# Two-layer trunk with HGRN, dilated attention, pooling and gated FFN

A Trainium2 kernel in Tile, and a series of changes to it. Each change is traced through the code, then its result is given.

Each of two layers projects the 256 tokens into an HGRN branch, a dilated attention branch and a pooling branch, merges them through gates, and then runs layer norm, a per-layer embedding gate and a gated FFN. Weights arrive in `chunks` of 8 KiB per partition; `split_chunk` turns each into a rounded `whi` and a remainder `wlo`, and `mm3` adds three matmuls per product into PSUM. Between weight chunks `step_end` calls `background`, which emits pieces of the generators `hgrn_task`, `attn_task` and `pool_task` from the first two entries of `tasks`, up to a budget of 3000. SBUF tiles come from tagged pools: "w" has seven slots, "m" four, "h" ten, and PSUM is divided into four "g" and four "t" banks. The framework derives the waits between tile accesses from the recorded reads and writes of each tile and gives out the slots of a tag in code order.

## The inputs

The reference program's inputs, by name, type and shape:

~~~text
x: float32 [1, 256, 1024]
p: float32 [2, 1, 256, 256]
w_in: float32 [2, 1024, 13824]
pool_w: float32 [2, 4, 256, 256]
pool_scale: float32 [2, 1024]
w_branch_a: float32 [2, 1024, 1024]
w_branch_b: float32 [2, 512, 1024]
w_branch_c: float32 [2, 1024, 1024]
hgrn_lb_logits: float32 [2, 2048]
hgrn_norm_w: float32 [2, 1024]
w_out: float32 [2, 1024, 1024]
ln1_g: float32 [2, 1024]
ln1_b: float32 [2, 1024]
w_ffn_gate: float32 [2, 1024, 2816]
w_ffn_up: float32 [2, 1024, 2816]
w_ffn_down: float32 [2, 2816, 1024]
w_ple_proj: float32 [2, 256, 1024]
w_ple_gate: float32 [2, 1024, 1024]
ln2_g: float32 [2, 1024]
ln2_b: float32 [2, 1024]
~~~

## The kernel

This version passes the check below.

~~~python
from contextlib import ExitStack
import concourse.bass as bass
import concourse.tile as tile
from concourse import mybir
from concourse._compat import with_exitstack
F32 = mybir.dt.float32
F32R = mybir.dt.float32r
I32 = mybir.dt.int32
AF = mybir.ActivationFunctionType
ALU = mybir.AluOpType
AX = mybir.AxisListType
P = 128
D = 1024
S = 256
KD = D // P
DEPTH = 2
ALPHA = (2 * DEPTH) ** 0.25
LN_EPS = 1e-5
RMS_EPS = 1e-6
FFN = 2816
NF = FFN // P
HEADS = 12
DH_SCALE = 128.0 ** -0.5
C_A, C_QA, C_KA, C_VA, C_QH, C_IH, C_FF, C_FB, C_GH, C_GATE = (
    0, 1024, 2560, 4096, 5632, 6656, 7680, 8704, 9728, 10752)
K_ID = 0
K_DIST = K_ID + P
K_MASK = K_DIST + 1024
K_TRIF = K_MASK + 544
K_TRIB = K_TRIF + 64
K_EDGE = K_TRIB + 64
K_END = K_EDGE + 4 * 16
def slope(h):
    return 2.0 ** (-8.0 * (h + 1) / HEADS)
def constants():
    import numpy as np
    c = np.zeros((P, K_END), np.float32)
    c[:, K_ID:K_ID + P] = np.eye(P, dtype=np.float32)
    tok = np.zeros(S, np.int64)
    for t in range(S):
        tok[(t % 2) * 128 + t // 2] = t
    rat = slope(4) / slope(0)
    dist = np.full((P, 2, 512), 1e30, np.float64)
    for qt in range(2):
        q = tok[qt * P:(qt + 1) * P][:, None]
        k = tok[None, :]
        off = np.abs(q - k)
        dist[:, qt, 0:256] = np.where(off <= 64, off, 1e30)
        k = tok[qt * P:(qt + 1) * P][None, :]
        off = np.abs(q - k)
        dist[:, qt, 256:384] = np.where((off % 4 == 0) & (off <= 256), off * rat, 1e30)
        dist[:, qt, 384:512] = np.where((off % 16 == 0) & (off <= 1024), off * rat * rat, 1e30)
    c[:, K_DIST:K_DIST + 1024] = dist.reshape(P, 1024)
    c[:, K_MASK:K_MASK + 544:32] = 1.0
    row = (np.arange(P) % 64)[:, None]
    col = np.arange(64)[None, :]
    c[:, K_TRIF:K_TRIF + 64] = row <= col
    c[:, K_TRIB:K_TRIB + 64] = row >= col
    for g in range(4):
        w = 2 << g
        h = w // 2
        for t in range(h):
            c[:, K_EDGE + 16 * g + t] = w / (t + h)
        for i, t in enumerate(range(S - h + 1, S)):
            c[:, K_EDGE + 16 * g + 8 + i] = w / (S - t + h)
    return c
@with_exitstack
def trunk(ctx: ExitStack, tc: tile.TileContext, x, p, w_in, pool_w, pool_scale, w_branch_a,
          w_branch_b, w_branch_c, hgrn_lb_logits, hgrn_norm_w, w_out, ln1_g, ln1_b, w_ffn_gate,
          w_ffn_up, w_ffn_down, w_ple_proj, w_ple_gate, ln2_g, ln2_b, consts, out):
    nc = tc.nc
    V, A, PE, G = nc.vector, nc.scalar, nc.tensor, nc.gpsimd
    cst = ctx.enter_context(tc.tile_pool(name="cst", bufs=1))
    sl = ctx.enter_context(tc.tile_pool(name="sl", bufs=1))
    wp = ctx.enter_context(tc.tile_pool(name="wp", bufs=3))
    tp = ctx.enter_context(tc.tile_pool(name="tp", bufs=1))
    sm = ctx.enter_context(tc.tile_pool(name="sm", bufs=4))
    psg = ctx.enter_context(tc.tile_pool(name="psg", bufs=4, space=bass.MemoryType.PSUM))
    pst = ctx.enter_context(tc.tile_pool(name="pst", bufs=4, space=bass.MemoryType.PSUM))
    def slot(tag, shape, dt=F32):
        return sl.tile(shape, dt, tag=tag, name=tag)
    def work(shape, dt=F32):
        return tp.tile(shape, dt, tag="w", bufs=7, name="w")
    def misc(shape, dt=F32):
        return tp.tile(shape, dt, tag="m", bufs=4, name="m")
    def half2k(shape, dt=F32):
        return tp.tile(shape, dt, tag="h", bufs=10, name="h")
    def small(shape, tag):
        return sm.tile(shape, F32, tag=tag, name=tag)
    def gbank():
        return psg.tile([P, 512], F32, tag="g", name="g")
    def tbank():
        return pst.tile([P, 512], F32, tag="t", name="t")
    def f(ap):
        return ap.bitcast(F32)
    xt = slot("x", [P, 2, D])
    nc.scalar.dma_start(out=xt[:, 0, :], in_=x[0, 0:P, :])
    nc.scalar.dma_start(out=xt[:, 1, :], in_=x[0, P:S, :])
    kc = cst.tile([P, K_END], F32, name="kc")
    nc.gpsimd.dma_start(out=kc, in_=consts)
    ident = kc[:, K_ID:K_ID + P]
    rows = tp.tile([64, P], F32, tag="h", bufs=10, name="rows")
    for i, src in enumerate((pool_scale, hgrn_norm_w)):
        nc.gpsimd.dma_start(out=rows[16 * i:16 * i + 16, :], in_=src.rearrange("l (k p) -> (l k) p", p=P))
    nc.gpsimd.dma_start(out=rows[32:64, :], in_=hgrn_lb_logits.rearrange("l (k p) -> (l k) p", p=P))
    psc = tbank()
    PE.transpose(psc[:, 0:64], rows, ident[0:64, 0:64])
    vec = cst.tile([P, 64], F32, name="vec")
    V.tensor_copy(out=vec, in_=psc[:, 0:64])
    lbm = cst.tile([P, 16], F32, name="lbm")
    lbe = cst.tile([P, 2, 16], F32, name="lbe")
    lbd = cst.tile([P, 16], F32, name="lbd")
    lb = cst.tile([P, 16], F32, name="lb")
    omlb = cst.tile([P, 16], F32, name="omlb")
    mhalf = cst.tile([P, 1], F32, name="mhalf")
    V.memset(mhalf, -0.5)
    V.tensor_tensor(out=lbm, in0=vec[:, 32:48], in1=vec[:, 48:64], op=ALU.max)
    for l in range(2):
        V.tensor_tensor(out=lbe[:, l, :], in0=vec[:, 32 + 16 * l:48 + 16 * l], in1=lbm, op=ALU.subtract)
    A.activation(out=lbe, in_=lbe, func=AF.Exp)
    V.tensor_tensor(out=lbd, in0=lbe[:, 0, :], in1=lbe[:, 1, :], op=ALU.add)
    V.reciprocal(out=lbd, in_=lbd)
    for l in range(2):
        V.tensor_tensor(out=lbe[:, l, :], in0=lbe[:, l, :], in1=lbd, op=ALU.mult)
    V.tensor_tensor(out=lb, in0=lbe[:, 0, :], in1=lbe[:, 1, :], op=ALU.add)
    V.tensor_tensor(out=lb, in0=lb, in1=lbe[:, 0, :], op=ALU.subtract)
    V.tensor_scalar(out=omlb, in0=lb, scalar1=-1.0, scalar2=1.0, op0=ALU.mult, op1=ALU.add)
    attF = cst.tile([P, 4, 64], F32, name="attF")
    attB = cst.tile([P, 4, 64], F32, name="attB")
    G.memset(attF, 0.0)
    G.memset(attB, 0.0)
    chunks = []
    def cols(w, c0):
        chunks.append((w[:, c0:c0 + 256].rearrange("(k p) c -> p k c", p=P), 8))
    def blk(w, r0, c0):
        chunks.append((w[r0:r0 + 512, c0:c0 + 512].rearrange("(k p) c -> p k c", p=P), 4))
    def rws(w, r0):
        chunks.append((w[r0:r0 + 256, :].rearrange("(k p) c -> p k c", p=P), 2))
    for l in range(DEPTH):
        for c0 in (C_IH, C_IH + 512, C_GH, C_GH + 512):
            blk(w_in[l], 0, c0)
            blk(w_in[l], 512, c0)
        for hp in range(4):
            for c0 in (C_QH, C_FF, C_FB):
                cols(w_in[l], c0 + 256 * hp)
        for c0 in (C_VA, C_VA + 512, C_VA + 1024):
            blk(w_in[l], 0, c0)
            blk(w_in[l], 512, c0)
        for jp in range(2):
            for c0 in (C_QA, C_KA):
                for g in range(3):
                    cols(w_in[l], c0 + 512 * g + 256 * jp)
        for g in range(4):
            cols(w_in[l], C_A + 256 * g)
        for c in range(4):
            cols(w_in[l], C_GATE + 2048 + 256 * c)
            cols(w_branch_c[l], 256 * c)
        chunks.append((pool_w[l].rearrange("g (k p) c -> p (g k) c", p=P), 8))
        for c in range(2):
            blk(w_branch_b[l], 0, 512 * c)
            cols(w_in[l], C_GATE + 1024 + 512 * c)
            cols(w_in[l], C_GATE + 1024 + 512 * c + 256)
        for c in range(4):
            cols(w_in[l], C_GATE + 256 * c)
            cols(w_branch_a[l], 256 * c)
        for c in range(4):
            rws(w_out[l], 256 * c)
        rws(w_ple_proj[l], 0)
        for c in range(2):
            blk(w_ple_gate[l], 0, 512 * c)
            blk(w_ple_gate[l], 512, 512 * c)
        for c in range(NF // 2):
            cols(w_ffn_gate[l], 256 * c)
            cols(w_ffn_up[l], 256 * c)
        for c in range(NF // 2):
            rws(w_ffn_down[l], 256 * c)
    NCH = len(chunks)
    raw, split = {}, {}
    pos = {"dma": 0, "split": 0, "use": 0}
    def dma_chunk():
        i = pos["dma"]
        if i >= NCH:
            return
        src, k = chunks[i]
        t = wp.tile([P, k, 2048 // k], F32, tag="raw", name="raw")
        nc.sync.dma_start(out=t, in_=src)
        raw[i] = t
        pos["dma"] += 1
    def split_chunk():
        i = pos["split"]
        if i >= NCH:
            return
        k = chunks[i][1]
        t = raw.pop(i)
        hi = wp.tile([P, k, 2048 // k], F32R, tag="whi", name="whi")
        lo = wp.tile([P, k, 2048 // k], F32R, tag="wlo", name="wlo")
        A.activation(out=hi, in_=t, func=AF.Copy)
        V.tensor_tensor(out=lo, in0=t, in1=f(hi), op=ALU.subtract)
        split[i] = (hi, lo)
        pos["split"] += 1
        dma_chunk()
    def use_chunk():
        i = pos["use"]
        pos["use"] += 1
        return split.pop(i)
    tasks = []
    busy = []
    def background(budget=3000, width=2):
        slept = set()
        while budget > 0:
            act = [t for t in tasks[:width] if id(t) not in slept]
            if not act:
                return
            t = act[0]
            try:
                c = next(t)
                if c is None:
                    slept.add(id(t))
                else:
                    budget -= c
            except StopIteration:
                tasks.remove(t)
    def drain():
        while tasks:
            background(10 ** 9)
    def step_end():
        split_chunk()
        background()
    for _ in range(3):
        dma_chunk()
    def mm3(ps, a, b, first, last):
        (ah, al), (bh, bl) = a, b
        PE.matmul(ps, lhsT=ah, rhs=bh, start=first, stop=False)
        PE.matmul(ps, lhsT=ah, rhs=bl, start=False, stop=False)
        PE.matmul(ps, lhsT=al, rhs=bh, start=False, stop=last)
    def gemm_cols(w, act, ps, nk=8, m0=0, nm=2):
        for m in range(nm):
            for k in range(nk):
                ms = slice((m0 + m) * P, (m0 + m + 1) * P)
                mm3(ps[:, m * S:(m + 1) * S], (w[0][:, k, ms], w[1][:, k, ms]),
                    act(k), k == 0, k == nk - 1)
    def xk(k):
        return xh[:, k, :], xl[:, k, :]
    def xtok(k, t):
        return xh[:, k, t * P:(t + 1) * P], xl[:, k, t * P:(t + 1) * P]
    def xperm(k, t):
        return xh[:, k, t:S:2], xl[:, k, t:S:2]
    def gemm_tok(ws, act, evac):
        for t in range(2):
            ps = gbank()
            for k in range(KD):
                w = ws[k // 4]
                mm3(ps, act(k, t), (w[0][:, k % 4, :], w[1][:, k % 4, :]), k == 0, k == KD - 1)
            evac(t, ps)
    def tok_block(act, evac):
        ws = [use_chunk(), use_chunk()]
        gemm_tok(ws, act, evac)
        step_end()
        step_end()
    def split_to(hi, lo, src, scale=None):
        if scale is None:
            A.activation(out=hi, in_=src, func=AF.Copy)
            V.tensor_tensor(out=lo, in0=src, in1=f(hi), op=ALU.subtract)
        else:
            A.activation(out=hi, in_=src, func=AF.Copy, scale=scale)
            V.scalar_tensor_tensor(out=lo, in0=src, scalar=scale, in1=f(hi), op0=ALU.mult, op1=ALU.subtract)
    def rsqrt(out, v, n):
        y = small([P, n], "rs_y")
        G.tensor_tensor(out=y, in0=v, in1=mhalf.to_broadcast([P, n]) if n > 1 else mhalf, op=ALU.pow)
        t = small([P, n], "rs_t")
        V.tensor_tensor(out=t, in0=y, in1=y, op=ALU.mult)
        V.tensor_tensor(out=t, in0=t, in1=v, op=ALU.mult)
        V.tensor_scalar(out=t, in0=t, scalar1=-0.5, scalar2=1.5, op0=ALU.mult, op1=ALU.add)
        V.tensor_tensor(out=out, in0=t, in1=y, op=ALU.mult)
    def transpose_x(t, hf):
        ps = tbank()
        for k in range(4):
            PE.transpose(ps[:, k * P:(k + 1) * P], xt[:, t, (4 * hf + k) * P:(4 * hf + k + 1) * P], ident)
        v = ps.rearrange("p (k t) -> p k t", t=P)
        split_to(xh[:, 4 * hf:4 * hf + 4, t * P:(t + 1) * P],
                 xl[:, 4 * hf:4 * hf + 4, t * P:(t + 1) * P], v)
    def layer_norm(t, gb, ress, then):
        st = small([P, 2, 6], "ln_st")
        for hf, (base, scale, ps) in enumerate(ress):
            dst = xt[:, t, 512 * hf:512 * hf + 512]
            if scale is None:
                V.tensor_tensor(out=dst, in0=base, in1=ps, op=ALU.add)
            else:
                V.scalar_tensor_tensor(out=dst, in0=base, scalar=scale, in1=ps, op0=ALU.mult, op1=ALU.add)
            V.bn_stats(out=st[:, hf, :], in_=dst)
        mv = small([P, 2], "ln_mv")
        V.bn_aggr(out=mv, in_=st)
        ve = small([P, 1], "ln_ve")
        V.tensor_scalar(out=ve, in0=mv[:, 1:2], scalar1=LN_EPS, scalar2=None, op0=ALU.add)
        r = small([P, 1], "ln_r")
        rsqrt(r, ve, 1)
        for hf in range(2):
            cs = slice(512 * hf, 512 * hf + 512)
            V.scalar_tensor_tensor(out=xt[:, t, cs], in0=xt[:, t, cs], scalar=mv[:, 0:1], in1=gb[:, 0, cs],
                                   op0=ALU.subtract, op1=ALU.mult)
            V.scalar_tensor_tensor(out=xt[:, t, cs], in0=xt[:, t, cs], scalar=r, in1=gb[:, 1, cs],
                                   op0=ALU.mult, op1=ALU.add)
            then(t, hf)
    def load_gb(tag, g, b):
        t = slot(tag, [P, 2, D])
        nc.scalar.dma_start(out=t[:, 0, :], in_=g[None, :].to_broadcast([P, D]))
        nc.scalar.dma_start(out=t[:, 1, :], in_=b[None, :].to_broadcast([P, D]))
        return t
    def hgrn_task(l, hp, q, ff, kf, fb, kb, vt, gt, oh, ol):
        F, B = attF, attB
        while busy:
            yield None
        busy.append(hp)
        dg = None
        smask = kc[:, K_MASK:K_MASK + 512]
        emask = kc[:, K_MASK + 1:K_MASK + 513]
        def c32(a):
            return a.rearrange("p (h b c u) -> p (h b) c u", h=2, c=2, u=32)
        def c4(a):
            return a.rearrange("p (h b c u) -> p h b c u", h=2, c=2, u=32)
        for d in range(2):
            fwd = d == 0
            e, la = (0, 1) if fwd else (1, 0)
            ft, kt = (ff, kf) if fwd else (fb, kb)
            f0 = ft[:, 1:513]
            Ct, Rt, inv = work([P, 512]), work([P, 512]), work([P, 512])
            if fwd:
                V.tensor_tensor_scan(out=Ct, data0=smask, data1=f0, initial=0.0, op0=ALU.max, op1=ALU.mult)
                yield 600
                V.tensor_tensor_scan(out=Rt[:, ::-1], data0=ft[:, 2:514][:, ::-1], data1=emask[:, ::-1],
                                     initial=0.0, op0=ALU.mult, op1=ALU.max)
            else:
                V.tensor_tensor_scan(out=Ct[:, ::-1], data0=emask[:, ::-1], data1=f0[:, ::-1],
                                     initial=0.0, op0=ALU.max, op1=ALU.mult)
                yield 600
                V.tensor_tensor_scan(out=Rt, data0=ft[:, 0:512], data1=smask, initial=0.0,
                                     op0=ALU.mult, op1=ALU.max)
            yield 600
            C, R, I, q3, k3 = c32(Ct), c32(Rt), c32(inv), c32(q), c32(kt)
            V.reciprocal(out=I[:, :, e, :], in_=R[:, :, e, :])
            yield 1670
            V.reciprocal(out=I[:, :, la, :], in_=C[:, :, la, :])
            yield 1670
            QI, KI = work([P, 512]), work([P, 512])
            q2, k2 = c32(QI), c32(KI)
            V.tensor_tensor(out=q2[:, :, e, :], in0=q3[:, :, e, :], in1=I[:, :, e, :], op=ALU.mult)
            V.tensor_tensor(out=q2[:, :, la, :], in0=q3[:, :, la, :], in1=C[:, :, la, :], op=ALU.mult)
            yield 660
            V.tensor_tensor(out=k2[:, :, e, :], in0=k3[:, :, e, :], in1=R[:, :, e, :], op=ALU.mult)
            V.tensor_tensor(out=k2[:, :, la, :], in0=k3[:, :, la, :], in1=I[:, :, la, :], op=ALU.mult)
            yield 660
            u = 31 if fwd else 0
            tot = c4(Ct)[:, :, :, :, u:u + 1]
            QL = work([P, 2, 5, 64])
            KL = work([P, 2, 5, 64])
            qb = range(1, 4) if fwd else range(0, 3)
            kb_ = range(0, 3) if fwd else range(1, 4)
            for L, blks, src, intra, own, far, fac in (
                    (QL, qb, q, QI, e, la, Ct), (KL, kb_, kt, KI, la, e, Rt)):
                for h in range(2):
                    b0 = blks[0]
                    cs = slice(h * S + 64 * b0, h * S + 64 * b0 + 192)
                    dst = L[:, h, 0:5:2, :].rearrange("p b (c u) -> p b c u", u=32)
                    def v(a):
                        return a[:, cs].rearrange("p (b c u) -> p b c u", c=2, u=32)
                    V.tensor_tensor(out=dst[:, :, own, :], in0=v(src)[:, :, own, :],
                                    in1=v(fac)[:, :, own, :], op=ALU.mult)
                    V.tensor_tensor(out=dst[:, :, far, :], in0=v(intra)[:, :, far, :],
                                    in1=tot[:, h, b0:b0 + 3, own, :].to_broadcast([P, 3, 32]), op=ALU.mult)
                    yield 400
            t64 = small([P, 2, 4, 1], "t64")
            V.tensor_tensor(out=t64, in0=tot[:, :, :, 0, :], in1=tot[:, :, :, 1, :], op=ALU.mult)
            for L, lo_side, sc in ((QL, not fwd, 2 if fwd else 1), (KL, fwd, 1 if fwd else 2)):
                s_pos, d_pos = (0, 1) if lo_side else (4, 3)
                V.tensor_tensor(out=L[:, :, d_pos, :], in0=L[:, :, s_pos, :],
                                in1=t64[:, :, sc, :].to_broadcast([P, 2, 64]), op=ALU.mult)
            yield 500
            yield None
            if dg is None:
                dg = tbank()
            for h in range(2):
                for b in range(4):
                    cs = slice(h * S + 64 * b, h * S + 64 * b + 64)
                    po, co = 64 * (b % 2), d * S + (2 * h + b // 2) * 64
                    PE.matmul(dg[po:po + 64, co:co + 64], lhsT=KI[:, cs], rhs=QI[:, cs], start=True, stop=True)
            if d == 0:
                cr, lg = tbank(), tbank()
            for h in range(2):
                for t in range(2):
                    po = 0 if fwd else 64
                    co = (2 * h + t) * 64
                    PE.matmul(cr[po:po + 64, co:co + 64], lhsT=KL[:, h, 4 * t, :], rhs=QL[:, h, 4 * t, :],
                              start=True, stop=True)
                qp = QL[:, h, 2:4, :] if fwd else QL[:, h, 1:3, :]
                kp = KL[:, h, 1:3, :] if fwd else KL[:, h, 2:4, :]
                co = (2 * h + d) * P
                PE.matmul(lg[:, co:co + P], lhsT=kp.rearrange("p b u -> p (b u)"),
                          rhs=qp.rearrange("p b u -> p (b u)"), start=True, stop=True)
            if d == 1:
                busy.clear()
            yield None
        for d, t, k in ((0, F, K_TRIF), (1, B, K_TRIB)):
            V.copy_predicated(out=t, mask=kc[:, k:k + 64].bitcast(I32)[:, None, :].to_broadcast([P, 4, 64]),
                              data=dg[:, d * S:(d + 1) * S].rearrange("p (g c) -> p g c", c=64))
            yield 330
        at = misc([P, 4, P])
        al = misc([P, 4, P])
        for hf in range(2):
            r = slice(64 * hf, 64 * hf + 64)
            A.activation(out=at[r, :, 64 * (1 - hf):64 * (1 - hf) + 64],
                         in_=cr[r, 0:256].rearrange("p (g c) -> p g c", c=64), func=AF.Copy)
            V.tensor_tensor(out=at[r, :, 64 * hf:64 * hf + 64], in0=F[r], in1=B[r], op=ALU.add)
        A.activation(out=al, in_=lg.rearrange("p (g c) -> p g c", c=P), func=AF.Copy)
        yield 660
        yield None
        po = tbank()
        for t in range(2):
            for h in range(2):
                hs = slice((2 * hp + h) * P, (2 * hp + h + 1) * P)
                o = po[:, (2 * t + h) * P:(2 * t + h + 1) * P]
                PE.matmul(o, lhsT=at[:, 2 * h + t, :], rhs=vt[:, t, hs], start=True, stop=False)
                PE.matmul(o, lhsT=al[:, 2 * h + 1 - t, :], rhs=vt[:, 1 - t, hs], start=False, stop=True)
        yield None
        ms = small([P, 4], "ms")
        sq = misc([P, 512])
        for i in range(4):
            A.activation(out=sq[:, i * P:(i + 1) * P], in_=po[:, i * P:(i + 1) * P], func=AF.Square,
                         accum_out=ms[:, i:i + 1])
        V.tensor_scalar(out=ms, in0=ms, scalar1=1.0 / P, scalar2=RMS_EPS, op0=ALU.mult, op1=ALU.add)
        r = small([P, 4], "rms")
        rsqrt(r, ms, 4)
        yield 700
        for t in range(2):
            for h in range(2):
                hs = slice((2 * hp + h) * P, (2 * hp + h + 1) * P)
                i = 2 * t + h
                V.scalar_tensor_tensor(out=gt[:, t, hs], in0=po[:, i * P:(i + 1) * P], scalar=r[:, i:i + 1],
                                       in1=gt[:, t, hs], op0=ALU.mult, op1=ALU.mult)
            yield 400
        yield None
        pt = tbank()
        for h in range(2):
            hs = slice((2 * hp + h) * P, (2 * hp + h + 1) * P)
            for t in range(2):
                PE.transpose(pt[:, h * S + t * P:h * S + (t + 1) * P], gt[:, t, hs], ident)
        yield None
        for h in range(2):
            k = 2 * hp + h
            nw = vec[:, 16 + 8 * l + k:17 + 8 * l + k]
            split_to(oh[:, k, :], ol[:, k, :], pt[:, h * S:(h + 1) * S], nw)
            yield 330
    def attn_task(j, qs, ks, va, vb, ob):
        hh = j % 2
        sj = slope(j)
        po = None
        for t in range(2):
            ts_ = slice(hh * S + t * P, hh * S + (t + 1) * P)
            ps = tbank()
            PE.matmul(ps[:, 0:256], lhsT=qs[0][:, ts_], rhs=ks[0][:, hh * S:(hh + 1) * S], start=True, stop=True)
            PE.matmul(ps[:, 256:384], lhsT=qs[1][:, ts_], rhs=ks[1][:, ts_], start=True, stop=True)
            PE.matmul(ps[:, 384:512], lhsT=qs[2][:, ts_], rhs=ks[2][:, ts_], start=True, stop=True)
            yield None
            sc = misc([P, 512])
            mx = small([P, 1], "mx")
            V.tensor_tensor_reduce(out=sc, in0=ps, in1=kc[:, K_DIST + 512 * t:K_DIST + 512 * t + 512],
                                   scale=sj, scalar=-3.0e38, op0=ALU.subtract, op1=ALU.max, accum_out=mx)
            nm = small([P, 1], "nm")
            V.tensor_scalar(out=nm, in0=mx, scalar1=-1.0, scalar2=None, op0=ALU.mult)
            den = small([P, 1], "den")
            A.activation(out=sc, in_=sc, func=AF.Exp, bias=nm, accum_out=den)
            yield 900
            rd = small([P, 1], "rd")
            V.reciprocal(out=rd, in_=den)
            V.tensor_scalar(out=sc, in0=sc, scalar1=rd, scalar2=None, op0=ALU.mult)
            yield 500
            yield None
            pp = tbank()
            for i in range(4):
                PE.transpose(pp[:, i * P:(i + 1) * P], sc[:, i * P:(i + 1) * P], ident)
            pt = misc([P, 512])
            A.activation(out=pt, in_=pp, func=AF.Copy)
            yield None
            if po is None:
                po = tbank()
            o = po[:, t * P:(t + 1) * P]
            js = slice(j * P, (j + 1) * P)
            PE.matmul(o, lhsT=va[:, 0, js], rhs=pt[:, 0:P], start=True, stop=False)
            PE.matmul(o, lhsT=va[:, 1, js], rhs=pt[:, P:2 * P], start=False, stop=False)
            PE.matmul(o, lhsT=va[:, t, 512 + j * P:512 + (j + 1) * P], rhs=pt[:, 2 * P:3 * P], start=False, stop=False)
            PE.matmul(o, lhsT=vb[:, t, js], rhs=pt[:, 3 * P:4 * P], start=False, stop=True)
        yield None
        src = po[:, 0:S].rearrange("p (r i) -> p r i", r=2)
        def nat(a):
            return a.rearrange("p (i r) -> p r i", r=2)
        split_to(nat(ob[:, 0, j, :]), nat(ob[:, 1, j, :]), src)
        yield 330
    def pool_task(g, a, mix):
        while busy:
            yield None
        busy.append(g)
        w = 2 << g
        h = w // 2
        cur = a
        lo = 0
        n = 272
        for s in range(g + 1):
            nxt = work([P, 2, 272])
            sh = 1 if s == 0 else 1 << (s - 1)
            l2 = lo + sh
            r2 = n if s == 0 else n - sh
            right = 0 if s == 0 else sh
            V.tensor_tensor(out=nxt[:, :, l2:r2], in0=cur[:, :, l2 - sh:r2 - sh],
                            in1=cur[:, :, l2 + right:r2 + right], op=ALU.add)
            cur, lo, n = nxt, l2, r2
            yield 620
        ed = kc[:, K_EDGE + 16 * g:K_EDGE + 16 * g + 16]
        V.tensor_tensor(out=cur[:, :, 8:8 + h], in0=cur[:, :, 8:8 + h],
                        in1=ed[:, None, 0:h].to_broadcast([P, 2, h]), op=ALU.mult)
        if h > 1:
            V.tensor_tensor(out=cur[:, :, 265 - h:264], in0=cur[:, :, 265 - h:264],
                            in1=ed[:, None, 8:7 + h].to_broadcast([P, 2, h - 1]), op=ALU.mult)
        V.scalar_tensor_tensor(out=a[:, :, 8:264], in0=cur[:, :, 8:264], scalar=1.0 / w, in1=a[:, :, 8:264],
                               op0=ALU.mult, op1=ALU.subtract)
        busy.clear()
        yield 850
        mh, ml = half2k([P, 2, S], F32R), half2k([P, 2, S], F32R)
        split_to(mh, ml, a[:, :, 8:264])
        mix[g] = (mh, ml)
        yield 600
    xh, xl = slot("xh", [P, KD, S], F32R), slot("xl", [P, KD, S], F32R)
    for t in range(2):
        for hf in range(2):
            transpose_x(t, hf)
    for _ in range(3):
        split_chunk()
    for l in range(DEPTH):
        vt = slot("s4", [P, 2, D])
        gt = slot("s5", [P, 2, D])
        for hf in range(2):
            def ev(t, ps):
                A.activation(out=vt[:, t, 512 * hf:512 * hf + 512], in_=ps, func=AF.Copy)
            tok_block(xtok, ev)
        for hf in range(2):
            def ev(t, ps):
                s = misc([P, 512])
                A.activation(out=s, in_=ps, func=AF.Sigmoid)
                V.tensor_tensor(out=gt[:, t, 512 * hf:512 * hf + 512], in0=ps, in1=s, op=ALU.mult)
            tok_block(xtok, ev)
        oh, ol = slot("sa", [P, KD, S], F32R), slot("sb", [P, KD, S], F32R)
        for hp in range(4):
            q = half2k([P, 512])
            ps = gbank()
            gemm_cols(use_chunk(), xk, ps)
            A.activation(out=q, in_=ps, func=AF.Sigmoid)
            V.tensor_tensor(out=q, in0=q, in1=ps, op=ALU.mult)
            step_end()
            fk = []
            for d in range(2):
                ft, kt = half2k([P, 514]), half2k([P, 512])
                V.memset(ft[:, 0:514:513], 1.0)
                ps = gbank()
                gemm_cols(use_chunk(), xk, ps)
                A.activation(out=ft[:, 1:513], in_=ps, func=AF.Sigmoid)
                A.activation(out=kt, in_=ps, func=AF.Sigmoid, scale=-1.0)
                if l > 0:
                    for h in range(2):
                        i = 8 * d + 2 * hp + h
                        V.tensor_scalar(out=ft[:, 1 + h * S:1 + (h + 1) * S], in0=ft[:, 1 + h * S:1 + (h + 1) * S],
                                        scalar1=omlb[:, i:i + 1], scalar2=lb[:, i:i + 1], op0=ALU.mult, op1=ALU.add)
                        V.tensor_scalar(out=kt[:, h * S:(h + 1) * S], in0=kt[:, h * S:(h + 1) * S],
                                        scalar1=omlb[:, i:i + 1], scalar2=None, op0=ALU.mult)
                fk += [ft, kt]
                if d == 1:
                    tasks.append(hgrn_task(l, hp, q, *fk, vt, gt, oh, ol))
                step_end()
        va = slot("s6", [P, 2, D])
        vb = slot("s7", [P, 2, 512])
        for c in range(3):
            def ev(t, ps):
                dst = va[:, t, 512 * c:512 * c + 512] if c < 2 else vb[:, t, :]
                A.activation(out=dst, in_=ps, func=AF.Copy)
            tok_block(xperm, ev)
        ob = slot("s8", [P, 2, 4, S], F32R)
        for jp in range(2):
            qk = []
            for i in range(6):
                ps = gbank()
                gemm_cols(use_chunk(), xk, ps)
                t = half2k([P, 512])
                for h in range(2):
                    A.activation(out=t[:, h * S:(h + 1) * S].rearrange("p (r i) -> p r i", r=2),
                                 in_=ps[:, h * S:(h + 1) * S].rearrange("p (i r) -> p r i", r=2),
                                 func=AF.Copy, scale=DH_SCALE / slope(2 * jp + h) if i < 3 else 1.0)
                qk.append(t)
                if i == 5:
                    for h in range(2):
                        tasks.append(attn_task(2 * jp + h, qk[0:3], qk[3:6], va, vb, ob))
                step_end()
        mix = {}
        for g in range(4):
            ps = gbank()
            gemm_cols(use_chunk(), xk, ps)
            a = half2k([P, 2, 272])
            V.memset(a[:, :, 0:8], 0.0)
            V.memset(a[:, :, 264:272], 0.0)
            A.activation(out=a[:, :, 8:264], in_=ps.rearrange("p (m t) -> p m t", t=S), func=AF.Copy)
            tasks.append(pool_task(g, a, mix))
            step_end()
        drain()
        mg = slot("s4", [P, KD, S])
        def gate(ps):
            s = misc([P, 512])
            A.activation(out=s, in_=ps, func=AF.Tanh, scale=0.5)
            return s
        def merge(s, y, c, first):
            dst = mg[:, 2 * c:2 * c + 2, :].rearrange("p m t -> p (m t)")
            if first:
                V.scalar_tensor_tensor(out=dst, in0=s, scalar=1.0, in1=y, op0=ALU.add, op1=ALU.mult)
            else:
                V.scalar_tensor_tensor(out=s, in0=s, scalar=1.0, in1=y, op0=ALU.add, op1=ALU.mult)
                V.tensor_tensor(out=dst, in0=dst, in1=s, op=ALU.add)
        for c in range(4):
            ps = gbank()
            gemm_cols(use_chunk(), xk, ps)
            s = gate(ps)
            step_end()
            ps = gbank()
            gemm_cols(use_chunk(), lambda k: (oh[:, k, :], ol[:, k, :]), ps)
            merge(s, ps, c, True)
            step_end()
        ph, pl_ = slot("s6", [P, KD, S], F32R), slot("s5", [P, KD, S], F32R)
        w = use_chunk()
        for g in range(4):
            ps = gbank()
            mh, ml = mix[g]
            for m in range(2):
                for k in range(2):
                    ms = slice(m * P, (m + 1) * P)
                    mm3(ps[:, m * S:(m + 1) * S], (w[0][:, 2 * g + k, ms], w[1][:, 2 * g + k, ms]),
                        (mh[:, k, :], ml[:, k, :]), k == 0, k == 1)
                i = 2 * g + m
                split_to(ph[:, i, :], pl_[:, i, :], ps[:, m * S:(m + 1) * S], vec[:, 8 * l + i:8 * l + i + 1])
        step_end()
        for c in range(2):
            pb = [gbank(), gbank()]
            w = use_chunk()
            for i in range(2):
                gemm_cols(w, lambda k: (ob[:, 0, k, :], ob[:, 1, k, :]), pb[i], nk=4, m0=2 * i)
            step_end()
            for i in range(2):
                ps = gbank()
                gemm_cols(use_chunk(), xk, ps)
                merge(gate(ps), pb[i], 2 * c + i, False)
                step_end()
        mh, ml = None, None
        for c in range(4):
            ps = gbank()
            gemm_cols(use_chunk(), xk, ps)
            s = gate(ps)
            step_end()
            ps = gbank()
            gemm_cols(use_chunk(), lambda k: (ph[:, k, :], pl_[:, k, :]), ps)
            merge(s, ps, c, False)
            if mh is None:
                mh, ml = slot("sa", [P, KD, S], F32R), slot("sb", [P, KD, S], F32R)
            ks = slice(2 * c, 2 * c + 2)
            A.activation(out=mh[:, ks, :], in_=mg[:, ks, :], func=AF.Copy, scale=0.5)
            V.scalar_tensor_tensor(out=ml[:, ks, :], in0=mg[:, ks, :], scalar=0.5, in1=f(mh[:, ks, :]),
                                   op0=ALU.mult, op1=ALU.subtract)
            step_end()
        pT = half2k([P, 2, S])
        nc.scalar.dma_start(out=pT, in_=p[l, 0].rearrange("(t p) c -> p t c", p=P))
        tph, tpl = half2k([P, 2, S], F32R), half2k([P, 2, S], F32R)
        ps = tbank()
        for k in range(2):
            for t in range(2):
                PE.transpose(ps[:, k * S + t * P:k * S + (t + 1) * P], pT[:, t, k * P:(k + 1) * P], ident)
        split_to(tph.rearrange("p k t -> p (k t)"), tpl.rearrange("p k t -> p (k t)"), ps)
        gb = load_gb("s5", ln1_g[l], ln1_b[l])
        def rows_gemm(n, late, act, base):
            banks = [[gbank(), gbank()], [gbank(), gbank()]]
            held = []
            def part(i, w, t):
                for k in range(2):
                    for hf in range(2):
                        cs = slice(512 * hf, 512 * hf + 512)
                        mm3(banks[t][hf], act(2 * i + k, t), (w[0][:, k, cs], w[1][:, k, cs]),
                            i == 0 and k == 0, i == n - 1 and k == 1)
            for i in range(n):
                w = use_chunk()
                if i < n - late:
                    part(i, w, 0)
                    part(i, w, 1)
                    step_end()
                else:
                    held.append((i, w))
            for t in range(2):
                for i, w in held:
                    part(i, w, t)
                    if t == 1:
                        step_end()
                base(t, banks[t])
        xh, xl = slot("xh", [P, KD, S], F32R), slot("xl", [P, KD, S], F32R)
        def ln1(t, b):
            layer_norm(t, gb, [(xt[:, t, 512 * hf:512 * hf + 512], ALPHA, b[hf]) for hf in range(2)], transpose_x)
        rows_gemm(4, 2, lambda k, t: (mh[:, k, t * P:(t + 1) * P], ml[:, k, t * P:(t + 1) * P]), ln1)
        pl2 = slot("s6", [P, 2, D])
        w = use_chunk()
        for t in range(2):
            for hf in range(2):
                ps = gbank()
                cs = slice(512 * hf, 512 * hf + 512)
                for k in range(2):
                    tk = slice(t * P, (t + 1) * P)
                    mm3(ps, (tph[:, k, tk], tpl[:, k, tk]), (w[0][:, k, cs], w[1][:, k, cs]), k == 0, k == 1)
                A.activation(out=pl2[:, t, cs], in_=ps, func=AF.Copy, scale=0.5)
        step_end()
        for hf in range(2):
            cs = slice(512 * hf, 512 * hf + 512)
            def ev(t, ps):
                s = gate(ps)
                V.scalar_tensor_tensor(out=s, in0=s, scalar=1.0, in1=pl2[:, t, cs], op0=ALU.add, op1=ALU.mult)
                V.scalar_tensor_tensor(out=xt[:, t, cs], in0=xt[:, t, cs], scalar=ALPHA, in1=s,
                                       op0=ALU.mult, op1=ALU.add)
            tok_block(xtok, ev)
        hs = [slot(tag, [P, 2, 4, S], F32R) for tag in ("sa", "sb", "s4", "s5", "s8")]
        hs.append(slot("s7", [P, 2, 2, S], F32R))
        for c in range(NF // 2):
            pg, pu = gbank(), gbank()
            gemm_cols(use_chunk(), xk, pg)
            s = misc([P, 2, S])
            A.activation(out=s, in_=pg.rearrange("p (m t) -> p m t", t=S), func=AF.Silu)
            step_end()
            gemm_cols(use_chunk(), xk, pu)
            V.tensor_tensor(out=s, in0=s, in1=pu.rearrange("p (m t) -> p m t", t=S), op=ALU.mult)
            i = 2 * (c % 2)
            split_to(hs[c // 2][:, 0, i:i + 2, :], hs[c // 2][:, 1, i:i + 2, :], s)
            step_end()
        gb = load_gb("s6", ln2_g[l], ln2_b[l])
        xh, xl = slot("xh", [P, KD, S], F32R), slot("xl", [P, KD, S], F32R)
        last = l == DEPTH - 1
        def store(t, hf):
            cs = slice(512 * hf, 512 * hf + 512)
            nc.sync.dma_start(out=out[0, t * P:(t + 1) * P, cs], in_=xt[:, t, cs])
        def ln2(t, b):
            layer_norm(t, gb, [(xt[:, t, 512 * hf:512 * hf + 512], None, b[hf]) for hf in range(2)],
                       store if last else transpose_x)
        def hact(k, t):
            a = hs[k // 4]
            tk = slice(t * P, (t + 1) * P)
            return a[:, 0, k % 4, tk], a[:, 1, k % 4, tk]
        rows_gemm(NF // 2, 3, hact, ln2)
_INS = ['x', 'p', 'w_in', 'pool_w', 'pool_scale', 'w_branch_a', 'w_branch_b', 'w_branch_c',
        'hgrn_lb_logits', 'hgrn_norm_w', 'w_out', 'ln1_g', 'ln1_b', 'w_ffn_gate', 'w_ffn_up',
        'w_ffn_down', 'w_ple_proj', 'w_ple_gate', 'ln2_g', 'ln2_b']
_OUTS = [((1, S, D), 'float32')]
def kernel(**inputs):
    import numpy as _np
    import concourse.bacc as _bacc
    import concourse.tile as _tile
    from concourse import mybir as _mybir
    from concourse.bass_utils import run_bass_kernel_spmd as _run
    nc = _bacc.Bacc("TRN2", target_bir_lowering=False, num_devices=1)
    arrays, args = {}, []
    given = {name: inputs[name] for name in _INS}
    given["consts"] = constants()
    for name, a in given.items():
        a = _np.ascontiguousarray(a)
        arrays[f"in_{name}_dram"] = a
        args.append(nc.dram_tensor(f"in_{name}_dram", a.shape, _mybir.dt.from_np(a.dtype), kind="ExternalInput").ap())
    for i, (shape, dtype) in enumerate(_OUTS):
        dt = _mybir.dt.from_np(_np.dtype(dtype))
        args.append(nc.dram_tensor(f"out_{i}_dram", shape, dt, kind="ExternalOutput").ap())
    with _tile.TileContext(nc) as tc:
        trunk(tc, *args)
    r = _run(nc, [arrays], core_ids=[0])
    got = tuple(r.results[0][f"out_{i}_dram"] for i in range(len(_OUTS)))
    return got[0]
~~~

## The check

Each version is built for the chip and then run in the instruction-level simulator with its race detector on. The run must end, and the outputs must be finite and agree with the reference within bounds. A version can fail by a data race (a PSUM bank conflict among them), a semaphore race, a deadlock, NaN or inf, wrong values, a read of memory that it has not written, or a refusal by the build. The simulator fills memory that was never written with NaN and refuses most reads of bytes that still belong to an earlier tile. Tile gives a tile its slot at its first write; tiles of one tag take their slots in the order in which the code first writes them, while other ready work may be reordered; a deadlock over slots is found when the kernel is built.

## Change 1, to the kernel above

~~~diff
--- before.py
+++ after.py
@@ -125,10 +125,10 @@
     V.tensor_tensor(out=lb, in0=lbe[:, 0, :], in1=lbe[:, 1, :], op=ALU.add)
     V.tensor_tensor(out=lb, in0=lb, in1=lbe[:, 0, :], op=ALU.subtract)
     V.tensor_scalar(out=omlb, in0=lb, scalar1=-1.0, scalar2=1.0, op0=ALU.mult, op1=ALU.add)
-    attF = cst.tile([P, 4, 64], F32, name="attF")
-    attB = cst.tile([P, 4, 64], F32, name="attB")
-    G.memset(attF, 0.0)
-    G.memset(attB, 0.0)
+    attF = [cst.tile([P, 4, 64], F32, name=f"attF{i}") for i in range(2)]
+    attB = [cst.tile([P, 4, 64], F32, name=f"attB{i}") for i in range(2)]
+    for t in attF + attB:
+        G.memset(t, 0.0)
     chunks = []
     def cols(w, c0):
         chunks.append((w[:, c0:c0 + 256].rearrange("(k p) c -> p k c", p=P), 8))
@@ -307,7 +307,7 @@
         nc.scalar.dma_start(out=t[:, 1, :], in_=b[None, :].to_broadcast([P, D]))
         return t
     def hgrn_task(l, hp, q, ff, kf, fb, kb, vt, gt, oh, ol):
-        F, B = attF, attB
+        F, B = attF[hp % 2], attB[hp % 2]
         while busy:
             yield None
         busy.append(hp)
~~~

The change replaces the single `attF` and `attB` tiles with two of each, all cleared by `G.memset`, and lets `hgrn_task` pick a pair by `hp % 2`. Two things are to be checked: whether each of the four tiles named in the comprehensions has its own slot in the `bufs=1` pool `cst`, and whether tasks sharing a pair finish reading `F` and `B` before the next `copy_predicated` writes them.

`cst` has `bufs=1`, and the names from f"attF{i}" and f"attB{i}" are four tags, so each tile owns a slot of 4 × 64 × 4 = 1,024 bytes. Tasks 0 and 2 share a pair. Task 0, served first in `tasks[:2]`, ends before task 2 enters, so its `F[r]` and `B[r]` reads precede task 2's `copy_predicated`, and the tracked accesses keep that order. Neither place breaks.

The byte count decides. With tiles padded to 32 bytes, `cst` takes 7,552 for `kc`, 672 for the small tiles and 4,096 for the four: 12,320. `sl` takes nine 8 KiB tags and `s7`, 77,824. `wp` takes 3 × 24 KiB, 73,728. `tp` takes 7 × 2,560 + 4 × 2,048 + 10 × 2,176 = 47,872. The sum is 211,744.

The Trainium skill's "SBUF — State Buffer" puts the usable space at about 208 KiB, or 212,992 bytes, which leaves at most about 1,248. `sm`, the last SBUF pool, needs four slots of twelve 32-byte tags and one of 64: 1,792. It cannot be placed, so the build refuses.

Verdict: the build refuses it.

Result: the version was refused by the build.

~~~text
ValueError: Not enough space for pool "sm" with 1.75 kb per partition, max_allocated=0 in MemoryType.SB. There was 1.0625 kb per partition left
  Pool allocated at kernel.py:77
  line 775, in kernel: trunk(tc, *args)
~~~

## Change 2, to the kernel above

~~~diff
--- before.py
+++ after.py
@@ -495,9 +495,6 @@
         split_to(nat(ob[:, 0, j, :]), nat(ob[:, 1, j, :]), src)
         yield 330
     def pool_task(g, a, mix):
-        while busy:
-            yield None
-        busy.append(g)
         w = 2 << g
         h = w // 2
         cur = a
@@ -521,7 +518,6 @@
                             in1=ed[:, None, 8:7 + h].to_broadcast([P, 2, h - 1]), op=ALU.mult)
         V.scalar_tensor_tensor(out=a[:, :, 8:264], in0=cur[:, :, 8:264], scalar=1.0 / w, in1=a[:, :, 8:264],
                                op0=ALU.mult, op1=ALU.subtract)
-        busy.clear()
         yield 850
         mh, ml = half2k([P, 2, S], F32R), half2k([P, 2, S], F32R)
         split_to(mh, ml, a[:, :, 8:264])
@@ -542,7 +538,7 @@
             tok_block(xtok, ev)
         for hf in range(2):
             def ev(t, ps):
-                s = misc([P, 512])
+                s = work([P, 512])
                 A.activation(out=s, in_=ps, func=AF.Sigmoid)
                 V.tensor_tensor(out=gt[:, t, 512 * hf:512 * hf + 512], in0=ps, in1=s, op=ALU.mult)
             tok_block(xtok, ev)
~~~

The change removes the `busy` lock from `pool_task` and moves the sigmoid tile `s` of the `gt` block from tag "m" to tag "w". Two things are to be checked: whether the `nxt` tiles of two interleaved `pool_task` generators always get one of the seven "w" slots without awaiting a reader later in the code, and whether earlier "w" tiles are released when `s` is first written.

`background` steps `act[0]`, the first unslept task of `tasks[:2]`, and only `yield None` makes a task sleep. Without the lock `pool_task` yields only 620, 850 and 600, so a second `pool_task` behind it gets no step before it returns. One task keeps two "w" tiles live, `cur` and `nxt`. Four `attn_task` entries stand between it and the last `hgrn_task`. Each of them sleeps seven times, and the second task of the window advances only after the first has slept. Once first, that `hgrn_task` sleeps at most eight times, so it is gone before the second `attn_task` ends. `attn_task` writes no "w" tile, so two of seven slots are in use.

`s` is written by `A.activation` and read on the next line, one live tile at a time. In layer 0 no "w" tile is older. In layer 1 `drain()` has already emitted every reader of the earlier ones, and `tasks` is empty during these `tok_block` calls. Each `s` of 2,048 bytes therefore finds a free slot of 2,560.

Verdict: it passes the check.

Result: the version passed the check.

## Change 3, on top of change 2

~~~diff
--- before.py
+++ after.py
@@ -489,9 +489,9 @@
             PE.matmul(o, lhsT=va[:, t, 512 + j * P:512 + (j + 1) * P], rhs=pt[:, 2 * P:3 * P], start=False, stop=False)
             PE.matmul(o, lhsT=vb[:, t, js], rhs=pt[:, 3 * P:4 * P], start=False, stop=True)
         yield None
-        src = po[:, 0:S].rearrange("p (r i) -> p r i", r=2)
+        src = po[:, 0:S].rearrange("p (a b c) -> p a b c", a=4, b=4)
         def nat(a):
-            return a.rearrange("p (i r) -> p r i", r=2)
+            return a.rearrange("p (c b a) -> p a b c", a=4, b=4)
         split_to(nat(ob[:, 0, j, :]), nat(ob[:, 1, j, :]), src)
         yield 330
     def pool_task(g, a, mix):
@@ -538,7 +538,7 @@
             tok_block(xtok, ev)
         for hf in range(2):
             def ev(t, ps):
-                s = work([P, 512])
+                s = misc([P, 512])
                 A.activation(out=s, in_=ps, func=AF.Sigmoid)
                 V.tensor_tensor(out=gt[:, t, 512 * hf:512 * hf + 512], in0=ps, in1=s, op=ALU.mult)
             tok_block(xtok, ev)
~~~

The change rewrites the views `src` and `nat` at the end of `attn_task` with a four-by-four factoring and returns the `gt` block's `s` to tag "m". Two things are to be checked: whether `nat` sends each column of `po` to the token that the query layout and `tok` assign to that column, and whether `s` always finds a free slot among the four of tag "m".

The query tiles copy `"p (i r) -> p r i"` into `"p (r i) -> p r i"` with r = 2, so column 128r + i of a head is token 2i + r. `tok[(t % 2) * 128 + t // 2] = t` states the same order for `K_DIST`. `po` inherits it, because `o = po[:, t * P:(t + 1) * P]` takes query half t. The new `src` reads column 64a + 16b + c, and the new `nat` writes it to token 16c + 4b + a. Column 1 holds token 2 and lands at token 16; column 64 holds token 128 and lands at token 1. The map is a permutation, so `ob` is fully written and finite, but it carries other tokens' attention.

In the `gt` block `tasks` is empty and `s` is read on the line after its write, so one of the four "m" slots is in use. That place holds.

`ob[:, 0, k, :]` and `ob[:, 1, k, :]` feed the `w_branch_b` product. `merge` adds that product into `mg` beside gates in natural token order, so in both layers the branch reaches the wrong tokens.

Verdict: it gives wrong values.

Result: the version gave wrong values.

~~~text
output 0 (1, 256, 1024): relative error 5.248e-02 (under 2e-2 is asked for); farthest at (0, 18, 973): -1.2557064294815063 for -1.5409705638885498
~~~

## Change 4, to the kernel above

~~~diff
--- before.py
+++ after.py
@@ -422,7 +422,7 @@
                 PE.matmul(o, lhsT=al[:, 2 * h + 1 - t, :], rhs=vt[:, 1 - t, hs], start=False, stop=True)
         yield None
         ms = small([P, 4], "ms")
-        sq = misc([P, 512])
+        sq = work([P, 512])
         for i in range(4):
             A.activation(out=sq[:, i * P:(i + 1) * P], in_=po[:, i * P:(i + 1) * P], func=AF.Square,
                          accum_out=ms[:, i:i + 1])
@@ -460,7 +460,7 @@
             PE.matmul(ps[:, 256:384], lhsT=qs[1][:, ts_], rhs=ks[1][:, ts_], start=True, stop=True)
             PE.matmul(ps[:, 384:512], lhsT=qs[2][:, ts_], rhs=ks[2][:, ts_], start=True, stop=True)
             yield None
-            sc = misc([P, 512])
+            sc = work([P, 512])
             mx = small([P, 1], "mx")
             V.tensor_tensor_reduce(out=sc, in0=ps, in1=kc[:, K_DIST + 512 * t:K_DIST + 512 * t + 512],
                                    scale=sj, scalar=-3.0e38, op0=ALU.subtract, op1=ALU.max, accum_out=mx)
@@ -477,7 +477,7 @@
             pp = tbank()
             for i in range(4):
                 PE.transpose(pp[:, i * P:(i + 1) * P], sc[:, i * P:(i + 1) * P], ident)
-            pt = misc([P, 512])
+            pt = work([P, 512])
             A.activation(out=pt, in_=pp, func=AF.Copy)
             yield None
             if po is None:
~~~

The change moves `sq` in `hgrn_task` and `sc` and `pt` in `attn_task` from tag "m" to tag "w". Two things are to be checked: whether the seven "w" slots cover `Ct` through `KL` of one `hgrn_task` while an interleaved `attn_task` holds `sc` across its yields, and whether `sq` gets a slot while the next `hgrn_task` holds its own "w" tiles.

`background` steps only `tasks[:2]`, so two tasks at most are under way, and `busy` lets one `hgrn_task` at a time hold `Ct` to `KL`. `inv` is read last by the lines that write `k2`, before `QL` exists, so the peak is six at `KL`: `Ct`, `Rt`, `QI`, `KI`, `QL`, `KL`. `attn_task` reads `sc` last in its four `PE.transpose` lines and only then writes `pt`, so it carries one "w" tile across any yield. Six plus one is seven, the number of slots. When `sc` itself is first written, the `hgrn_task` sleeps with four tiles at most. Two attention tasks need two slots, and `cur`, `nxt` and one attention tile need three.

`sq` is written by four `A.activation` lines with no yield between them and is never read, so it is live only there. Even if the next `hgrn_task` were then paused at `yield 400` with its six tiles, that would again make seven. At every first write the earlier tiles with accesses still to come in code number six or fewer, so a slot is always found.

Verdict: it passes the check.

Result: the version passed the check.

## Change 5, to the kernel above

~~~diff
--- before.py
+++ after.py
@@ -542,7 +542,7 @@
             tok_block(xtok, ev)
         for hf in range(2):
             def ev(t, ps):
-                s = misc([P, 512])
+                s = work([P, 512])
                 A.activation(out=s, in_=ps, func=AF.Sigmoid)
                 V.tensor_tensor(out=gt[:, t, 512 * hf:512 * hf + 512], in0=ps, in1=s, op=ALU.mult)
             tok_block(xtok, ev)
@@ -588,8 +588,8 @@
                 gemm_cols(use_chunk(), xk, ps)
                 t = half2k([P, 512])
                 for h in range(2):
-                    A.activation(out=t[:, h * S:(h + 1) * S].rearrange("p (r i) -> p r i", r=2),
-                                 in_=ps[:, h * S:(h + 1) * S].rearrange("p (i r) -> p r i", r=2),
+                    A.activation(out=t[:, h * S:(h + 1) * S].rearrange("p (a b c) -> p a b c", a=4, b=4),
+                                 in_=ps[:, h * S:(h + 1) * S].rearrange("p (c b a) -> p a b c", a=4, b=4),
                                  func=AF.Copy, scale=DH_SCALE / slope(2 * jp + h) if i < 3 else 1.0)
                 qk.append(t)
                 if i == 5:
~~~

The change writes the attention query and key tiles `t` through a four-by-four factored view and moves the `gt` block's `s` to tag "w". Two things are to be checked: whether the new column order of `t` agrees with the token order in `K_DIST`, `xperm` and `nat`, and whether every earlier "w" tile can be released when `s` is first written.

The new copy reads `ps` as (c b a) and writes `t` as (a b c) with a = b = 4, so column 64a + 16b + c of `t` holds token 16c + 4b + a. `K_DIST` is built from `tok`, where column 128r + i is token 2i + r. `xperm` slices `t:S:2`, so row i of value half r is token 2i + r, and `nat` writes output column 128r + i to token 2i + r. These three still agree with one another, but not with `t`. Column 1 of `t` is token 16, while the other three take it for token 2.

The score of column 1 against column 0 thus pairs tokens 16 and 0 with a stored distance of 2 instead of 16. The probability of key column 1 then multiplies token 2's value row, and the result of query column 1 is stored at token 2. Window masks, biases, values and destinations are all mismatched, though finite.

`s` is first written when `tasks` is empty and `drain()` has emitted all earlier "w" readers, so one slot of seven is in use and that place holds. The attention branch enters `mg` with wrong values.

Verdict: it gives wrong values.

Result: the version gave wrong values.

~~~text
output 0 (1, 256, 1024): relative error 4.043e-02 (under 2e-2 is asked for); farthest at (0, 3, 282): -1.1941817998886108 for -0.9502333998680115
~~~

## Change 6, on top of change 2

~~~diff
--- before.py
+++ after.py
@@ -81,8 +81,6 @@
         return sl.tile(shape, dt, tag=tag, name=tag)
     def work(shape, dt=F32):
         return tp.tile(shape, dt, tag="w", bufs=7, name="w")
-    def misc(shape, dt=F32):
-        return tp.tile(shape, dt, tag="m", bufs=4, name="m")
     def half2k(shape, dt=F32):
         return tp.tile(shape, dt, tag="h", bufs=10, name="h")
     def small(shape, tag):
@@ -125,10 +123,10 @@
     V.tensor_tensor(out=lb, in0=lbe[:, 0, :], in1=lbe[:, 1, :], op=ALU.add)
     V.tensor_tensor(out=lb, in0=lb, in1=lbe[:, 0, :], op=ALU.subtract)
     V.tensor_scalar(out=omlb, in0=lb, scalar1=-1.0, scalar2=1.0, op0=ALU.mult, op1=ALU.add)
-    attF = cst.tile([P, 4, 64], F32, name="attF")
-    attB = cst.tile([P, 4, 64], F32, name="attB")
-    G.memset(attF, 0.0)
-    G.memset(attB, 0.0)
+    attF = [cst.tile([P, 4, 64], F32, name=f"attF{i}") for i in range(2)]
+    attB = [cst.tile([P, 4, 64], F32, name=f"attB{i}") for i in range(2)]
+    for t in attF + attB:
+        G.memset(t, 0.0)
     chunks = []
     def cols(w, c0):
         chunks.append((w[:, c0:c0 + 256].rearrange("(k p) c -> p k c", p=P), 8))
@@ -204,7 +202,6 @@
         pos["use"] += 1
         return split.pop(i)
     tasks = []
-    busy = []
     def background(budget=3000, width=2):
         slept = set()
         while budget > 0:
@@ -307,11 +304,9 @@
         nc.scalar.dma_start(out=t[:, 1, :], in_=b[None, :].to_broadcast([P, D]))
         return t
     def hgrn_task(l, hp, q, ff, kf, fb, kb, vt, gt, oh, ol):
-        F, B = attF, attB
-        while busy:
-            yield None
-        busy.append(hp)
-        dg = None
+        F, B = attF[hp % 2], attB[hp % 2]
+        dg, cr, lg = tbank(), None, None
+        QK = []
         smask = kc[:, K_MASK:K_MASK + 512]
         emask = kc[:, K_MASK + 1:K_MASK + 513]
         def c32(a):
@@ -375,36 +370,34 @@
                 V.tensor_tensor(out=L[:, :, d_pos, :], in0=L[:, :, s_pos, :],
                                 in1=t64[:, :, sc, :].to_broadcast([P, 2, 64]), op=ALU.mult)
             yield 500
+            QK.append((QI, KI, QL, KL))
             yield None
-            if dg is None:
-                dg = tbank()
             for h in range(2):
                 for b in range(4):
                     cs = slice(h * S + 64 * b, h * S + 64 * b + 64)
                     po, co = 64 * (b % 2), d * S + (2 * h + b // 2) * 64
                     PE.matmul(dg[po:po + 64, co:co + 64], lhsT=KI[:, cs], rhs=QI[:, cs], start=True, stop=True)
-            if d == 0:
+            if cr is None:
                 cr, lg = tbank(), tbank()
             for h in range(2):
                 for t in range(2):
+                    qs, ks = (4 * t, 4 * t) if fwd else (4 * t, 4 * t)
                     po = 0 if fwd else 64
                     co = (2 * h + t) * 64
-                    PE.matmul(cr[po:po + 64, co:co + 64], lhsT=KL[:, h, 4 * t, :], rhs=QL[:, h, 4 * t, :],
+                    PE.matmul(cr[po:po + 64, co:co + 64], lhsT=KL[:, h, ks, :], rhs=QL[:, h, qs, :],
                               start=True, stop=True)
                 qp = QL[:, h, 2:4, :] if fwd else QL[:, h, 1:3, :]
                 kp = KL[:, h, 1:3, :] if fwd else KL[:, h, 2:4, :]
                 co = (2 * h + d) * P
                 PE.matmul(lg[:, co:co + P], lhsT=kp.rearrange("p b u -> p (b u)"),
                           rhs=qp.rearrange("p b u -> p (b u)"), start=True, stop=True)
-            if d == 1:
-                busy.clear()
             yield None
         for d, t, k in ((0, F, K_TRIF), (1, B, K_TRIB)):
             V.copy_predicated(out=t, mask=kc[:, k:k + 64].bitcast(I32)[:, None, :].to_broadcast([P, 4, 64]),
                               data=dg[:, d * S:(d + 1) * S].rearrange("p (g c) -> p g c", c=64))
             yield 330
-        at = misc([P, 4, P])
-        al = misc([P, 4, P])
+        at = work([P, 4, P])
+        al = work([P, 4, P])
         for hf in range(2):
             r = slice(64 * hf, 64 * hf + 64)
             A.activation(out=at[r, :, 64 * (1 - hf):64 * (1 - hf) + 64],
@@ -422,7 +415,7 @@
                 PE.matmul(o, lhsT=al[:, 2 * h + 1 - t, :], rhs=vt[:, 1 - t, hs], start=False, stop=True)
         yield None
         ms = small([P, 4], "ms")
-        sq = misc([P, 512])
+        sq = work([P, 512])
         for i in range(4):
             A.activation(out=sq[:, i * P:(i + 1) * P], in_=po[:, i * P:(i + 1) * P], func=AF.Square,
                          accum_out=ms[:, i:i + 1])
@@ -460,7 +453,7 @@
             PE.matmul(ps[:, 256:384], lhsT=qs[1][:, ts_], rhs=ks[1][:, ts_], start=True, stop=True)
             PE.matmul(ps[:, 384:512], lhsT=qs[2][:, ts_], rhs=ks[2][:, ts_], start=True, stop=True)
             yield None
-            sc = misc([P, 512])
+            sc = work([P, 512])
             mx = small([P, 1], "mx")
             V.tensor_tensor_reduce(out=sc, in0=ps, in1=kc[:, K_DIST + 512 * t:K_DIST + 512 * t + 512],
                                    scale=sj, scalar=-3.0e38, op0=ALU.subtract, op1=ALU.max, accum_out=mx)
@@ -477,7 +470,7 @@
             pp = tbank()
             for i in range(4):
                 PE.transpose(pp[:, i * P:(i + 1) * P], sc[:, i * P:(i + 1) * P], ident)
-            pt = misc([P, 512])
+            pt = work([P, 512])
             A.activation(out=pt, in_=pp, func=AF.Copy)
             yield None
             if po is None:
@@ -596,7 +589,7 @@
         for g in range(4):
             ps = gbank()
             gemm_cols(use_chunk(), xk, ps)
-            a = half2k([P, 2, 272])
+            a = work([P, 2, 272])
             V.memset(a[:, :, 0:8], 0.0)
             V.memset(a[:, :, 264:272], 0.0)
             A.activation(out=a[:, :, 8:264], in_=ps.rearrange("p (m t) -> p m t", t=S), func=AF.Copy)
@@ -605,7 +598,7 @@
         drain()
         mg = slot("s4", [P, KD, S])
         def gate(ps):
-            s = misc([P, 512])
+            s = work([P, 512])
             A.activation(out=s, in_=ps, func=AF.Tanh, scale=0.5)
             return s
         def merge(s, y, c, first):
@@ -724,7 +717,7 @@
         for c in range(NF // 2):
             pg, pu = gbank(), gbank()
             gemm_cols(use_chunk(), xk, pg)
-            s = misc([P, 2, S])
+            s = work([P, 2, S])
             A.activation(out=s, in_=pg.rearrange("p (m t) -> p m t", t=S), func=AF.Silu)
             step_end()
             gemm_cols(use_chunk(), xk, pu)
~~~

The change removes `misc` and the `busy` lock, moves those tiles and the pool input `a` to tag "w", and doubles `attF` and `attB`. Two things are to be checked: whether seven "w" slots suffice, in code order, for two interleaved tasks that each hold `QI`, `KI`, `QL` and `KL`, and whether four "t" banks suffice for both tasks' `dg`, `cr` and `lg`.

Call the first two `hgrn_task` generators T0 and T1; each `step_end` grants 3000. Call 1 stops T0 after 600 + 600 + 1670 + 1670, and call 2 after 660 + 660 + 4 × 400 + 500. In call 3 T0 sleeps alone. In call 4 T0 emits its d = 0 matmuls and sleeps, and T1, appended just before, writes `Ct`, `Rt`, `inv` and stops at 4540. In call 5 T0 writes its d = 1 `Ct`, `Rt`, `inv`. In call 6 it writes `QI`, the seventh live "w" tile, and then needs `KI`.

T1's three tiles are still to be read by the lines that write T1's `QI` and `KI`, and those tiles come after T0's `KI` in the tag's order. T0's `Rt` and `inv` are read by the two `k2` lines, `Ct` and `QI` by the later `QL` lines, and all of these stand at or behind the `KI` write. Seven slots are held and none can be released, so the circle is closed.

The "t" banks do not bind here: T0's `dg`, `cr` and `lg` take three of four, and T1 has not reached its matmuls.

Verdict: it deadlocks.

Result: the version deadlocked.

~~~text
DeadlockException: Deadlock detected!
Tile w_971 (needed by I-974, InstTensorTensor from kernel.py::344) is waiting for a slot of tag 'w' (without tag= or offset=, a tile's tag is its name) of pool 'tp' (bufs=7); all of that tag's slots are held by w_838, w_839, w_840, w_903, w_904, w_905, w_970.
Tile h_991 (needed by I-1043, InstActivation from kernel.py::553) is waiting for a slot of tag 'h' (without tag= or offset=, a tile's tag is its name) of pool 'tp' (bufs=10); all of that tag's slots are held by h_437, h_556, h_623, h_702, h_761, h_762, h_845, h_910, h_911, h_990.
Tile g_1305 (needed by I-1306, InstMatmult from kernel.py::230) is waiting for a slot of tag 'g' (without tag= or offset=, a tile's tag is its name) of pool 'psg' (bufs=4); all of that tag's slots are held by g_1071, g_1145, g_1230, g_993.
[cut]
~~~

## Change 7, to the kernel above

~~~diff
--- before.py
+++ after.py
@@ -177,13 +177,17 @@
     NCH = len(chunks)
     raw, split = {}, {}
     pos = {"dma": 0, "split": 0, "use": 0}
+    def pieces(i, k):
+        n = {0: 4, 1: 2}.get(i, 1)
+        return [slice(j * k // n, (j + 1) * k // n) for j in range(n)]
     def dma_chunk():
         i = pos["dma"]
         if i >= NCH:
             return
         src, k = chunks[i]
         t = wp.tile([P, k, 2048 // k], F32, tag="raw", name="raw")
-        nc.sync.dma_start(out=t, in_=src)
+        for ks in pieces(i, k):
+            nc.sync.dma_start(out=t[:, ks, :], in_=src[:, ks, :])
         raw[i] = t
         pos["dma"] += 1
     def split_chunk():
@@ -194,8 +198,9 @@
         t = raw.pop(i)
         hi = wp.tile([P, k, 2048 // k], F32R, tag="whi", name="whi")
         lo = wp.tile([P, k, 2048 // k], F32R, tag="wlo", name="wlo")
-        A.activation(out=hi, in_=t, func=AF.Copy)
-        V.tensor_tensor(out=lo, in0=t, in1=f(hi), op=ALU.subtract)
+        for ks in pieces(i, k):
+            A.activation(out=hi[:, ks, :], in_=t[:, ks, :], func=AF.Copy)
+            V.tensor_tensor(out=lo[:, ks, :], in0=t[:, ks, :], in1=f(hi[:, ks, :]), op=ALU.subtract)
         split[i] = (hi, lo)
         pos["split"] += 1
         dma_chunk()
~~~

The change splits the load and the hi/lo conversion of the first weight chunk into four pieces and of the second into two, using `pieces`. Two things are to be checked: whether the slices from `pieces` cover every `k` plane of `raw`, `whi` and `wlo` exactly once, and whether each conversion and each matmul waits for the piece of the shared tile that it reads.

The first two entries of `chunks` come from `blk(w_in[l], 0, c0)` and `blk(w_in[l], 512, c0)`, each with k = 4 planes of 512 columns. `pieces(0, 4)` gives 0:1, 1:2, 2:3 and 3:4; `pieces(1, 4)` gives 0:2 and 2:4; every other index gives 0:k. `dma_chunk` and `split_chunk` loop over the same list, so each plane of `raw`, `whi` and `wlo` is written exactly once.

The Trainium skill's "DMA: Bandwidth & Descriptors" says that a later DMA may finish before an earlier one, so the order in which the pieces are issued does not by itself show a reader that its piece has landed. The framework derives waits from the access history of the tile. The `A.activation` that reads `t[:, ks, :]` has the DMA into those planes as its writer, and the `V.tensor_tensor` after it depends on that DMA and on `hi[:, ks, :]`. `gemm_tok` reads `w[0][:, k % 4, :]` and `w[1][:, k % 4, :]`, both written by recorded pieces, so its matmuls wait too. A `raw` slot is released only after all its accessors, the last piece included, so no next load overwrites a plane still to be converted.

Verdict: it passes the check.

Result: the version passed the check.

## Change 8, to the kernel above

~~~diff
--- before.py
+++ after.py
@@ -557,10 +557,11 @@
             fk = []
             for d in range(2):
                 ft, kt = half2k([P, 514]), half2k([P, 512])
-                V.memset(ft[:, 0:514:513], 1.0)
                 ps = gbank()
                 gemm_cols(use_chunk(), xk, ps)
                 A.activation(out=ft[:, 1:513], in_=ps, func=AF.Sigmoid)
+                V.tensor_scalar(out=ft[:, 0:514:513], in0=ft[:, 1:513:511], scalar1=1.0, scalar2=1.0,
+                                op0=ALU.max, op1=ALU.min)
                 A.activation(out=kt, in_=ps, func=AF.Sigmoid, scale=-1.0)
                 if l > 0:
                     for h in range(2):
~~~

The change replaces the `V.memset` of the two border columns of `ft` with a `tensor_scalar` max/min after the sigmoid, reading `ft[:, 1:513:511]`. Two things are to be checked: whether that view names only written, finite columns, so that columns 0 and 513 become exactly 1.0, and whether `ft`, now first written by the sigmoid, still takes its "h" slot in an order that can be satisfied.

`ft[:, 1:513:511]` names columns 1 and 512, and `ft[:, 0:514:513]` names columns 0 and 513. The line before, `A.activation(out=ft[:, 1:513], in_=ps, func=AF.Sigmoid)`, writes both source columns with finite values, and the read waits for that write of the same tile. A maximum with 1.0 followed by a minimum with 1.0 gives exactly 1.0 for any finite input. The layer-1 rescaling touches only columns 1 to 512, and `hgrn_task`, which reads `ft[:, 0:512]` and `ft[:, 2:514]`, is appended after the border write.

Between the old memset and the sigmoid stand only `ps = gbank()` and `gemm_cols`, which write no "h" tile, and no `background` call. First writes in tag "h" therefore keep the order `q`, `ft`, `kt`, `ft`, `kt` for each `hp`. The sigmoid may hold a "g" bank while it waits for a slot. The slots are released by readers that stand earlier in the code or in earlier `hgrn_task` generators, which write "w", "m", "t" and `sm` tiles but no "h" or "g" tile. That release never depends on `ps` or `ft`, so the wait ends.

Verdict: it passes the check.

Result: the version passed the check.
